# A change to a kernel

A Trainium2 kernel in raw Bass. Each change is traced through the code before it is run; then its result is given, and at the end why.

## The inputs

From the reference program:

~~~python
D_MODEL = 1024
BATCH = 1
SEQ = 256
DEPTH = 2
GRID_W = 64
CTX_LEN = 256
N_HEADS = 16
HEAD_DIM = D_MODEL // N_HEADS
NA_ROWS = 8
NA_COLS = 16
CONV_WIDTH = 3
FFN_HIDDEN = -(-8 * D_MODEL // (3 * 256)) * 256
EPS = 1e-6
NEG_INF = -1e30
DEPTH_2 = 1
N_ATTN_HEADS = 8
ATTN_HEAD_DIM = 64
KV_LATENT = 256
N_IDX_HEADS = 8
IDX_HEAD_DIM = 32
TOPK_MAX = 256
Q_BLOCK = 128
N_RWKV_HEADS = 8
RWKV_HEAD_DIM = 64
DECAY_LORA = 64
AAA_LORA = 64
GATE_LORA = 160
N_GROUPS = 4
EXPERTS_PER_GROUP = 8
N_EXPERTS = N_GROUPS * EXPERTS_PER_GROUP
D_EXPERT = 512
TOP_K_EXPERTS = 2
NORM_EPS = 1e-6
GN_EPS = 64e-5
ATTN_W = N_ATTN_HEADS * ATTN_HEAD_DIM
RWKV_W = N_RWKV_HEADS * RWKV_HEAD_DIM
IDX_Q_W = N_IDX_HEADS * IDX_HEAD_DIM
SHIFT_W = 3 * RWKV_W + DECAY_LORA + AAA_LORA + GATE_LORA
IN_SPLITS = (ATTN_W, KV_LATENT, IDX_Q_W, IDX_HEAD_DIM, N_IDX_HEADS, SHIFT_W, D_MODEL, D_MODEL)
IN_W = ATTN_W + KV_LATENT + IDX_Q_W + IDX_HEAD_DIM + N_IDX_HEADS + SHIFT_W + 2 * D_MODEL
def setup_inputs(seed=0):
    out = dict(first_inputs(seed))
    for name, value in second_inputs(seed + 1).items():
        if name != "x":
            out[name + "_2"] = value
    return out
def setup_inputs(seed=0):
    import zlib
    import numpy as np
    out = dict(_drawn_inputs(seed))
    spreads = {}
    factors = {'attn_q_norm': 8.0,
     'attn_k_norm': 8.0,
     'attn_rpb': 60.301,
     'mix_norm_g_2': 4.759,
     'kv_norm_g_2': 64.0,
     'q_norm_g_2': 64.0,
     'k_norm_g_2': 64.0,
     'rwkv_w2_2': 52.704,
     'rwkv_a0_2': 8.0,
     'rwkv_a2_2': 3.239,
     'rwkv_k_k_2': 64.0,
     'rwkv_k_a_2': 8.0,
     'rwkv_r_k_2': 2.752,
     'rwkv_ln_w_2': 64.0,
     'rwkv_ln_b_2': 64.0,
     'moe_norm_g_2': 22.905,
     'router_expert_bias_2': 64.0,
     'rwkv_w0_2': 8.0}
    for name, (base, spread) in spreads.items():
        noise = np.random.default_rng([zlib.crc32(name.encode()), seed]).standard_normal(out[name].shape)
        drawn = base * np.exp(spread * noise) if base else spread * noise
        out[name] = __import__('jax').numpy.asarray(drawn.astype(out[name].dtype))
    for name, factor in factors.items():
        out[name] = (out[name] * factor).astype(out[name].dtype)
    return out
~~~

## The kernel

This version passes the check below. Parts that the changes do not touch are left out, as marked.

~~~python
from contextlib import ExitStack
import numpy as np
import concourse.bass as bass
from concourse import mybir
F32 = mybir.dt.float32
ALU = mybir.AluOpType
ACT = mybir.ActivationFunctionType
AX = mybir.AxisListType
P = 128
D = 1024
KD = D // P
SEQ = 256
FH = 2816
KF = FH // P
# ... lines 15 to 74 left out
FOLD_T, FOLD_S = 11264, (18304, 19712, 16896, 21120)
def count_products():
    before, total = {}, 0
# ... lines 78 to 111 left out
VECS = [
    ("cs", 24), ("b_ada", 144), ("g_norm", 48), ("conv_w", 24), ("qk1", 2), ("qk2", 2), ("g_lat", 2),
    ("mu", 15), ("w0", 4), ("a0", 4), ("k_k", 4), ("k_a", 4), ("r_k", 4), ("ln_w", 4), ("ln_b", 4),
# ... lines 115 to 129 left out
def build(nc, xin, ada, cond, vecs, consts, colmask, dist, reset, rpb, rank_c, W, out):
    plan = plan_stream()
    MMB = count_products()
    with ExitStack() as ctx:
# ... lines 134 to 136 left out
        def sem(name):
            if name not in sems:
                sems[name] = ctx.enter_context(nc.semaphore(name))
            return sems[name]
        ring = sb("ring", RING)
        X = sb("X", 4096)
        A = sb("A", 20480)
# ... lines 144 to 215 left out
        HID = A[:, 4096:15360]
# ... lines 217 to 262 left out
        TI, TIT = A[:, 18176:19200], A[:, 19200:20224]
# ... lines 264 to 292 left out
        HID4 = HID[:, 0:KF * 512].rearrange("p (k s t) -> p k s t", k=KF, s=2)
        FT = [A[:, 0:2816].rearrange("p (k t) -> p k t", k=11),
              ring[:, FOLD_T:FOLD_T + 2816].rearrange("p (k t) -> p k t", k=11), HID4[:, 0:11, 0, :],
              ring[:, FOLD_T + 2816:FOLD_T + 5632].rearrange("p (k t) -> p k t", k=11)]
        FS = [ring[:, o:o + 1408].rearrange("p (k m) -> p k m", k=11) for o in FOLD_S]
# ... lines 298 to 383 left out
        def _(sp):
# ... lines 385 to 394 left out
            def consumed(name, i):
# ... lines 396 to 400 left out
                elif name == "kvup":
                    sp.wait_ge(sem("va_mm"), 2)
                elif name == "gsig":
                    sp.wait_ge(sem("sig_mm"), i + 1)
                else:
                    sp.wait_ge(sem("product"), MMB[name] + (sig[name] * (i + 1)))
# ... lines 407 to 430 left out
            def expert_used(trip, i):
# ... lines 432 to 435 left out
                elif j == 7:
                    sp.wait_ge(sem("gu_mm"), it + 1)
                elif j < 11:
# ... lines 439 to 465 left out
        def _(pool):
# ... lines 467 to 481 left out
                pool.wait_ge(sem("product"), MMB["ada0"] + 5 if i < 2 else MMB["conv"] + 3 * (i - 1))
# ... lines 483 to 488 left out
            for i in range(1, 12):
                fold_conv(i)
                n, half = divmod(i - 1, 2)
                if n:
                    group_loads(n, range(2 * half, 2 * half + 2))
# ... lines 494 to 500 left out
                pool.wait_ge(sem("product"), MMB["conv"] + 3 * (7 + i))
# ... lines 502 to 514 left out
            def fold_weights(s):
# ... lines 516 to 520 left out
                    pool.wait_ge(sem("product"), MMB["cout"] + 16)
                elif s == 2:
                    pool.wait_ge(sem("h_ready"), HB[1] + 2 * KD)
                else:
                    pool.wait_ge(sem("product"), MMB["fin0"] + 3 * (s - 1))
# ... lines 526 to 534 left out
            for s in range(3, 22):
                fold_weights(s)
                n, half = divmod(s - 3, 2)
                group_loads(PG_BASE[1] + 1 + n, range(2 * half, 2 * half + 2))
            def fold_out(i, third):
                w0 = slot("fout0", 2 * i, 0, 2816).rearrange("p (k m) -> p k m", k=KF)
                w1 = slot("fout0", 2 * i + 1, 0, 2816).rearrange("p (k m) -> p k m", k=KF)
                a11, a12, a21, a22 = w0[:, 0:11], w0[:, 11:22], w1[:, 0:11], w1[:, 11:22]
                done = MMB["fout0"] + 4 * (i - 1)
                n = 84 + 4 * i
                if third:
                    pool.wait_ge(sem("product"), done + 4 if i else MMB["fin0"] + 3 * 22)
                    pool.tensor_tensor(FS[2], a11, a21, ALU.subtract).then_inc(sem("pool_made"), 1)
# ... lines 548 to 550 left out
                pool.wait_ge(sem("product"), done + 3 if i else MMB["fin0"] + 3 * 20)
                pool.tensor_tensor(FS[0], a21, a22, ALU.add).then_inc(sem("pool_made"), 1)
                pool.wait_ge(sem("pool_made"), n + 1)
                pool.tensor_tensor(FS[1], FS[0], a11, ALU.subtract).then_inc(sem("pool_made"), 1)
                pool.wait_ge(sem("pool_made"), n + 2)
                pool.tensor_tensor(FS[3], a12, FS[1], ALU.subtract).then_inc(sem("pool_made"), 1)
# ... lines 557 to 567 left out
            pool.wait_ge(sem("folded"), 137)
# ... lines 569 to 591 left out
            def fold_fin1(j):
# ... lines 593 to 598 left out
                elif j > 2:
                    pool.wait_ge(sem("product"), MMB["fin1"] + 3 * (j - 1))
# ... lines 601 to 613 left out
            pool.wait_ge(sem("product"), MMB["fout1"] + (8))
# ... lines 615 to 640 left out
        def _(act):
# ... lines 642 to 681 left out
                    act.wait_ge(sem("product"), MMB["ada0"] + 4)
# ... lines 683 to 701 left out
                act.wait_ge(sem("product"), MMB["fin0"] + 3)
# ... lines 703 to 706 left out
                    act.wait_ge(sem("product"), MMB["fin0"] + 3 * s + 1)
                    act.activation(FIRST, PS[:, 7, (s % 2) * 256:(s % 2) * 256 + 256], ACT.Copy).then_inc(sem("ffn_act"), 1)
                    act.wait_ge(sem("folded"), 4 + 5 * (s - 1) + 3)
# ... lines 710 to 713 left out
                act.wait_ge(sem("product"), MMB["fin1"] + 1)
# ... lines 715 to 720 left out
                    act.wait_ge(sem("product"), MMB["fin1"] + 3 * j + 1)
                    if j >= 2:
                        act.wait_ge(sem("folded"), F1_BASE + 4 + 5 * (j - 2) + 1)
# ... lines 724 to 726 left out
                    act.wait_ge(sem("folded"), F1_BASE + 4 + 5 * j)
                    act.activation(F1G[:, :, 0, :], F1G[:, :, 0, :], ACT.Silu).then_inc(sem("ffn_act"), 1)
                hidden(10)
            def head_norm(i, bank):
# ... lines 731 to 733 left out
                elif i < 10:
                    act.wait_ge(sem("hn_mm"), i + 1)
                elif i < 16:
                    act.wait_ge(sem("folded"), folded_kv((i - 10) // 2, 3 + 2 * (i % 2)))
                elif i < 20:
                    act.wait_ge(sem("product"), MMB["win"] + (i - 16 + 5))
# ... lines 740 to 743 left out
                src = K1[:, i - 8, :] if 10 <= i < 16 else Q1[:, 0, :] if i == 0 else PS[:, bank, 0:T]
# ... lines 745 to 788 left out
            def shifted(half, signal):
                for c in range(4 * half, 4 * half + 4):
                    act.activation(XG[:, c * P:(c + 1) * P], PS[:, 2 + half, (c % 4) * P:(c % 4 + 1) * P], ACT.Identity,
# ... lines 792 to 848 left out
            act.wait_ge(sem("product"), MMB["conv"] + 1)
            act.activation(CV[0], PS[:, 0, :], ACT.Copy).then_inc(sem("c_copied"), 1)
            for i in range(1, 12):
                act.wait_ge(sem("product"), MMB["conv"] + 3 * i + 1)
# ... lines 853 to 856 left out
                act.wait_ge(sem("product"), MMB["cout"] + 4 * i + 1)
# ... lines 858 to 863 left out
                act.wait_ge(sem("product"), MMB["fout0"] + 4 * i + 1)
                if i:
                    act.wait_ge(sem("folded"), 113 + 5 * (i - 1) + 1)
# ... lines 867 to 870 left out
            act.wait_ge(sem("product"), MMB["fout0"] + 15)
# ... lines 872 to 875 left out
                    act.wait_ge(sem("folded"), folded_kv(f - 1, 1))
# ... lines 877 to 902 left out
            def win_copy(i, bank):
# ... lines 904 to 907 left out
                act.wait_ge(sem("product"), MMB["win"] + (i + 1))
                act.activation(WIN[i], PS[:, bank, 0:SEQ], ACT.Copy).then_inc(sem("win_copied"), 1)
# ... lines 910 to 917 left out
            def value_copy(t, bank):
                act.wait_ge(sem("va_mm"), t + 1)
                act.activation(VA[:, t, :], PS[:, bank, :], ACT.Copy).then_inc(sem("va_copied"), 1)
# ... lines 921 to 957 left out
            def gate_raw(m, bank):
                act.wait_ge(sem("sig_mm"), m + 1)
                act.activation(SG[:, m, :], PS[:, bank, :], ACT.Copy).then_inc(sem("gate_sig"), 1)
# ... lines 961 to 965 left out
            for m in range(4):
                act.activation(WW[:, m * 256:(m + 1) * 256], PS[:, m // 2, (m % 2) * 256:(m % 2) * 256 + 256],
                               ACT.Sigmoid, bias=vec("w0", m, m + 1)).then_inc(sem("lora_sig"), 1)
# ... lines 969 to 974 left out
            act.wait_ge(sem("product"), MMB["lora"] + (1))
# ... lines 976 to 1043 left out
        def _(pe):
            pe.wait_ge(sem("cond"), 1)
            pe.wait_ge(sem("consts_in"), 16)
            def keep_on(bank, n):
                for i in range(n):
                    pe.matmul(PS[:, bank, 0:256], ident, C[:, 0:256], start=True, stop=True)
# ... lines 1050 to 1056 left out
                mm.then_inc(sem("product"), 1)
# ... lines 1058 to 1063 left out
                mm.then_inc(sem("product"), 1)
# ... lines 1065 to 1085 left out
            def norm_ahead(n, left):
                norm_sums(n)
                for k in range(KD):
# ... lines 1089 to 1091 left out
                    mm = pe.matmul(PS[:, 6, 0:AHEAD], left(k), ahead(n)[:, k, :], start=(k == 0), stop=(k == KD - 1))
                mm.then_inc(sem("u_mm"), 1)
                return mm
            def head_sums(src, bank):
                for m in range(4):
                    mm = pe.matmul(PS[32 * m:32 * m + 32, bank, 0:SEQ], bo64[:, 48:80], src[:, m * SEQ:(m + 1) * SEQ],
# ... lines 1098 to 1106 left out
            def h_wait(n, k, s=0):
                if n == 0 and k % 2:
                    pe.wait_ge(sem("h_odd"), s * KD // 2 + k // 2 + 1)
                elif n == 0:
# ... lines 1111 to 1113 left out
            def first_product(n, out, left):
                for s in range(2):
                    for k in range(KD):
                        h_wait(n, k, s)
                        mm = pe.matmul(out[:, s * SEQ:(s + 1) * SEQ], left(k), H4[:, k, s, :], start=(k == 0), stop=(k == KD - 1))
                return mm
            def conv_in_folded():
# ... lines 1121 to 1125 left out
                mm.then_inc(sem("product"), 2)
                for i in range(1, 12):
# ... lines 1128 to 1131 left out
                    def fold(bank, half, left, right):
                        for k in range(4):
                            mm = pe.matmul(PS[:, bank, half * 256:half * 256 + 256], left[:, k], right[:, k],
                                           start=(k == 0), stop=(k == 3))
                        return mm
                    if i >= 3:
                        pe.wait_ge(sem("cv_folded"), 4 + 5 * (i - 2))
                    elif i == 2:
                        pe.wait_ge(sem("conv_mixed"), 1)
                    pe.wait_ge(sem("c_copied"), i)
                    fold(7, i % 2, w[:, 0, 0:4], H4[:, 0:4, 1, :]).then_inc(sem("product"), 1)
# ... lines 1143 to 1147 left out
                    fold(b + 1, 0, f[1], CFH[:, 1]).then_inc(sem("product"), 1)
                    fold(b, 1, w[:, 1, 4:8], CFH[:, 3])
                    fold(b + 2, 0, f[0], CFH[:, 0])
                    fold(b + 2, 1, f[2], CFH[:, 2]).then_inc(sem("product"), 1)
            def ffn_in_folded():
# ... lines 1153 to 1157 left out
                              start=(k == 0), stop=(k == KD - 1))
                for k in range(KD):
                    h_wait(1, k, 0)
                    mm = pe.matmul(PS[:, 1, :], slot("fin0", 0, k * 256 + 128, k * 256 + 256),
                                   h_of(k, 512), start=(k == 0), stop=(k == KD - 1))
                mm.then_inc(sem("product"), 3)
                for s in range(1, 22):
                    slot_landed(pe, "fin0", s)
                    w = slot("fin0", s, 0, 2048).rearrange("p (k g m) -> p g k m", k=KD, g=2)
                    f = FW4[s % 2]
                    b = 3 * (s % 2)
                    def fold(bank, half, left, right):
                        for k in range(4):
                            mm = pe.matmul(PS[:, bank, half * 256:half * 256 + 256], left[:, k], right[:, k],
                                           start=(k == 0), stop=(k == 3))
                        return mm
                    if s >= 3:
                        pe.wait_ge(sem("folded"), 4 + 5 * (s - 2))
                    elif s == 2:
                        pe.wait_ge(sem("hid_done"), 3)
                    else:
                        pe.wait_ge(sem("u_out"), AHEAD_OUT[1])
                    if s >= 2:
                        pe.wait_ge(sem("ffn_act"), 2 * (s - 1))
                    fold(7, s % 2, w[:, 0, 0:4], H4[:, 0:4, 1, :]).then_inc(sem("product"), 1)
                    fold(b + 1, 1, w[:, 0, 4:8], H4[:, 4:8, 1, :])
                    pe.wait_ge(sem("pool_made"), 4 * s)
                    fold(b, 0, f[:, 3], H4[:, 4:8, 0, :])
                    if s == 1:
                        pe.wait_ge(sem("folded"), 4)
                    fold(b + 1, 0, f[:, 1], FH4[:, 1]).then_inc(sem("product"), 1)
                    fold(b, 1, w[:, 1, 4:8], FH4[:, 3])
                    fold(b + 2, 0, f[:, 0], FH4[:, 0])
                    fold(b + 2, 1, f[:, 2], FH4[:, 2]).then_inc(sem("product"), 1)
            def fin1_turned(j):
                pe.wait_ge(sem("hid_done"), 24 + j + 1)
                for q in range(4):
                    mm = pe.transpose(PS[:, 3 * (j % 2) + 1, q * P:(q + 1) * P], F1H[j % 2][:, q, :], ident)
                mm.then_inc(sem("tr_att"), 1)
            def ffn_in():
                slot_landed(pe, "fin1", 0)
                norm_ahead(3, lambda k: slot("fin1", 0, k * 256, k * 256 + 128))
                for g in range(2):
                    for n in range(1 - g, 2):
                        for k in range(KD):
                            if g == 0:
                                h_wait(3, k)
                            w = n * 2048 + k * 256 + g * 128
                            mm = pe.matmul(PS[:, g, n * 256:n * 256 + 256], slot("fin1", 0, w, w + 128), h_of(k, SEQ),
                                           start=(k == 0), stop=(k == KD - 1))
                    mm.then_inc(sem("product"), 1 + g)
                for j in range(1, 11):
                    slot_landed(pe, "fin1", j)
                    a11, a12, a21, a22 = fin1_weights(j)
                    f = F1W[j % 2]
                    b = 3 * (j % 2)
                    def fold(bank, half, tokens, weights):
                        for k in range(4):
                            mm = pe.matmul(PS[:, bank, half * 256:half * 256 + 256], tokens[:, k], weights[:, k],
                                           start=(k == 0), stop=(k == 3))
                        return mm
                    if j >= 2:
                        pe.wait_ge(sem("ffn_act"), 54 + 2 * (j - 1))
                    else:
                        pe.wait_ge(sem("u_out"), AHEAD_OUT[3])
                    fold(7, j % 2, H2[:, 0:4, 1], a11).then_inc(sem("product"), 1)
                    if j == 2:
                        pe.wait_ge(sem("hid_done"), 24 + 1)
                    if j >= 3:
                        pe.wait_ge(sem("pt_att"), 2 * HEADS1 + j - 2)
                    fold(b + 1, 1, H2[:, 4:8, 1], a12)
                    pe.wait_ge(sem("pool_made"), FOLDS + 2 + 3 * j)
                    fold(b, 0, H2[:, 4:8, 0], f[:, 3])
                    if j == 1:
                        pe.wait_ge(sem("folded"), F1_BASE + 4)
                    fold(b + 1, 0, F1T[:, 1], f[:, 1]).then_inc(sem("product"), 1)
                    fold(b, 1, F1T[:, 3], a22)
                    if j >= 2:
                        fin1_turned(j - 1)
                    fold(b + 2, 0, F1T[:, 0], f[:, 0])
# ... lines 1238 to 1245 stand in the diff
                for i in range(4):
                    slot_landed(pe, "fout0", 2 * i)
                    w0 = slot("fout0", 2 * i, 0, 2816).rearrange("p (k m) -> p k m", k=KF)
                    w1 = slot("fout0", 2 * i + 1, 0, 2816).rearrange("p (k m) -> p k m", k=KF)
                    b = 3 * (i % 2)
                    if i < 2:
                        pe.wait_ge(sem("folded"), 4 + 5 * (20 + i))
                    else:
# ... lines 1254 to 1272 stand in the diff
                    else:
                        fold(b + 2, 0, FS[0], FT[0])
                        fold(b + 2, 1, FS[2], FT[2]).then_inc(sem("product"), 1)
                        pe.wait_ge(sem("folded"), 113 + 5 * 3)
                        fold(0, 0, w1[:, 11:22], FT[3]).then_inc(sem("product"), 1)
            def conv_out_folded():
                b11, b12, b21, b22 = YC4[:, 0:4, 1, :], YC4[:, 0:4, 0, :], YC4[:, 4:8, 1, :], YC4[:, 4:8, 0, :]
                def fold(bank, half, left, right):
                    for k in range(4):
                        if left is a12 and i == 0 and k == 2:
                            pe.wait_ge(sem("conv_done"), KD)
                        mm = pe.matmul(PS[:, bank, half * 256:half * 256 + 256], left[:, k], right[:, k],
                                       start=(k == 0), stop=(k == 3))
                    return mm
                for i in range(4):
                    slot_landed(pe, "cout", i // 2)
                    a11, a12, a21, a22 = cout_weights(i)
                    f = COUT_S[i]
                    b = 3 * (i % 2)
                    if i < 2:
                        pe.wait_ge(sem("cv_folded"), 4 + 5 * (10 + i))
                    else:
                        pe.wait_ge(sem("cv_folded"), COUT_BASE + 5 * (i - 1))
                    pe.wait_ge(sem("c_copied"), 12 + i)
                    if i == 0:
                        pe.wait_ge(sem("conv_done"), KD - 2)
                    fold(7, i % 2, a11, b11).then_inc(sem("product"), 1)
                    if i == 0:
                        pe.wait_ge(sem("conv_mixed"), 9)
                        pe.wait_ge(sem("cv_sums"), 44 + 4)
                        fold(b + 2, 0, f[:, 0], COUT_T[:, 0])
                    fold(b + 1, 1, a12, b21)
                    pe.wait_ge(sem("cv_sums"), 44 + 4 * (i + 1))
                    fold(b, 0, f[:, 3], b22)
                    if i == 0:
                        pe.wait_ge(sem("conv_mixed"), 10)
                    fold(b + 1, 0, f[:, 1], COUT_T[:, 1]).then_inc(sem("product"), 1)
                    if i == 0:
                        pe.wait_ge(sem("conv_mixed"), 12)
                    if i < 3:
                        if i:
                            fold(b + 2, 0, f[:, 0], COUT_T[:, 0])
                        fold(b, 1, a22, COUT_T[:, 3]).then_inc(sem("product"), 1)
                        fold(b + 2, 1, f[:, 2], COUT_T[:, 2]).then_inc(sem("product"), 1)
                    else:
                        fold(b + 2, 0, f[:, 0], COUT_T[:, 0])
                        fold(b + 2, 1, f[:, 2], COUT_T[:, 2]).then_inc(sem("product"), 1)
                        pe.wait_ge(sem("cv_folded"), COUT_BASE + 5 * 3)
                        fold(0, 0, a22, COUT_T[:, 3]).then_inc(sem("product"), 1)
            def ffn_out():
                pe.wait_ge(sem("pt_att"), 2 * HEADS1 + 9)
                for m in range(KD):
                    slot_landed(pe, "fout1", m)
                    if m >= 4:
                        pe.wait_ge(sem("res_done"), RB["fout1"] + m - 3)
                    for k in range(KF):
                        if m == 0 and k == 14:
                            fin1_turned(10)
                        if m == 0 and k == 20:
                            pe.wait_ge(sem("pt_att"), 2 * HEADS1 + 10)
                        mm = pe.matmul(PS[:, FOUT1_BANKS[m % 4], 0:SEQ], slot("fout1", m, k * 128, k * 128 + 128),
                                       HID[:, k * SEQ:(k + 1) * SEQ], start=(k == 0), stop=(k == KF - 1))
                    mm.then_inc(sem("product"), 1)
            def out_proj(stage, rhs_of, T):
                s2 = T // SEQ
                for m in range(KD):
                    if m % 4 == 0:
                        slot_landed(pe, stage, m // 4)
                    if m >= 4:
                        pe.wait_ge(sem("res_done"), RB[stage] + (m - 3) * s2)
                    for k in range(KD):
                        if stage == "aout" and m == 0:
                            pe.wait_ge(sem("o_att"), k + 1)
                        if stage == "wout" and m == 0 and k in (0, KD - 1):
                            pe.wait_ge(sem("merged"), KD if k else KD - 1)
                        mm = pe.matmul(PS[:, m % 4, 0:T],
                                       slot(stage, m // 4, k * 512 + (m % 4) * 128, k * 512 + (m % 4) * 128 + 128),
                                       rhs_of(k), start=(k == 0), stop=(k == KD - 1))
                    mm.then_inc(sem("product"), 1)
            def head_stat(i, stat):
# ... lines 1353 to 1355 left out
            def gate_part(m, bank, a, b):
                if a == 0:
                    slot_landed(pe, "gsig", m)
                for i in range(a, b):
                    g, kk = divmod(i, KD)
                    mm = pe.matmul(PS[:, bank, g * 256:g * 256 + 256], slot("gsig", m, g * 1024 + kk * 128, g * 1024 + kk * 128 + 128),
# ... lines 1362 to 1440 left out
                        pe.wait_ge(sem("folded"), folded_kv(6, 5))
# ... lines 1442 to 1445 left out
            def pe_gathered():
                def gather(p, half):
                    for c in range(4 * half, 4 * half + 4):
                        for t in range(2):
                            mm = pe.matmul(PS[:, 2 + half, (c % 4) * P:(c % 4) * P + P], XT[:, t, c * P:(c + 1) * P],
# ... lines 1451 to 1481 left out
                def down(j, q, half):
                    for e in range(EG):
                        mm = pe.matmul(PS[CAP * e:CAP * (e + 1), 2 + half, :], HF[:, q * P + e * CAP:q * P + (e + 1) * CAP],
                                       expert_slot(j + 8 + q, e * D + half * 512, e * D + half * 512 + 512),
                                       start=(q == 0), stop=(q == 3), tile_position=(0, CAP * e))
                    return mm
                def turn(trip, n, first=False, last=False):
# ... lines 1489 to 1492 left out
                    for k in range(KD):
                        if first:
                            pe.wait_ge(sem("xg_act" if k < 4 else "xg_dve"), k % 4 + 1)
                        elif k == 4:
# ... lines 1497 to 1655 left out
            for f in range(7):
# ... lines 1657 to 1659 left out
                def fold(bank, half, weights, tokens):
                    for k in range(4):
                        left, right = (weights[:, k], tokens[:, k]) if f < 3 else (tokens[:, k, o:o + P], weights[:, k])
                        mm = pe.matmul(PS[:, bank, half * 256:half * 256 + 256], left, right, start=(k == 0), stop=(k == 3))
                    return mm
# ... lines 1665 to 1668 left out
                elif f == 1:
                    pe.wait_ge(sem("hn_done"), 10)
                else:
                    pe.wait_ge(sem("folded"), folded_kv(f - 2, 5))
# ... lines 1673 to 1684 left out
                    pe.wait_ge(sem("folded"), folded_kv(5, 5))
# ... lines 1686 to 1688 left out
                    pe.wait_ge(sem("folded"), 137)
# ... lines 1690 to 1701 left out
            def win_product(i, bank):
# ... lines 1703 to 1707 left out
                for k in range(KD):
                    if i == 1:
                        h_wait(4, k)
                    mm = pe.matmul(PS[:, bank, 0:SEQ],
                                   slot("win", i // 4, k * 512 + (i % 4) * 128, k * 512 + (i % 4) * 128 + 128),
                                   XN[:, k * SEQ:(k + 1) * SEQ], start=(k == 0), stop=(k == KD - 1))
                mm.then_inc(sem("product"), 2 if i == 1 else 1)
# ... lines 1715 to 1728 left out
            def key_product(j, bank):
                for k in range(2):
                    mm = pe.matmul(PS[:, bank, 0:SEQ], slot("kvup", 0, k * 1024 + j * 128, k * 1024 + j * 128 + 128),
                                   LATB[:, k * SEQ:(k + 1) * SEQ], start=(k == 0), stop=(k == 1))
                mm.then_inc(sem("hn_mm"), 1)
            def value_product(t, bank):
                for k in range(2):
                    mm = pe.matmul(PS[:, bank, :], LATB[:, k * SEQ + t * P:k * SEQ + (t + 1) * P],
                                   slot("kvup", 0, k * 1024 + 512, k * 1024 + 1024), start=(k == 0), stop=(k == 1))
                mm.then_inc(sem("va_mm"), 1)
            for i in range(12):
                if 4 <= i < 8:
                    copied(i - 4)
                elif i >= 8:
# ... lines 1743 to 1813 left out
            mm.then_inc(sem("product"), 1)
# ... lines 1815 to 1840 left out
            for i, (left, right) in enumerate(((BB, KK), (RK, KK), (BB, RR), (RK, RR))):
# ... lines 1842 to 1847 left out
                for c in range(NCH):
                    for hp in range(HP):
                        for h in range(2):
                            b = b0 + c // 2
                            o = ((c % 2) * HP + hp) * 64
                            mm = pe.matmul(PS[64 * h:64 * h + 64, b, o:o + 64], f64(left, c, hp, h),
                                           f64(right, c, hp, h), start=True, stop=True)
# ... lines 1855 to 1860 left out
            def level_first(lv, b):
# ... lines 1862 to 1865 left out
                elif lv == 1:
# ... lines 1867 to 1869 left out
                for c, hp, h, r, o in blocks(b):
                    right = c64(TI, c, hp, h) if lv else con("id64")[r:r + 64, :]
                    mm = pe.matmul(PS[r:r + 64, b, o:o + 64], c64(mx, c, hp, h), right, start=True, stop=True)
# ... lines 1873 to 1898 left out
            for c in range(NCH):
# ... lines 1900 to 1922 left out
                elif c == 2:
# ... lines 1924 to 1974 left out
                mm.then_inc(sem("product"), 1)
# ... lines 1976 to 2010 left out
        def _(dve):
# ... lines 2012 to 2019 left out
            dve.memset(SC3[:, 0:1], 0.0).then_inc(sem("hid_done"), 2)
# ... lines 2021 to 2025 left out
            def ada_group(l, g, half=None):
# ... lines 2027 to 2029 left out
                for q in range(PARTS) if half is None else range(2 * half, 2 * half + 2):
# ... lines 2031 to 2050 left out
                dve.wait_ge(sem("product"), MMB["ada0"] + PE_G + 1)
# ... lines 2052 to 2082 left out
            def residual(i):
# ... lines 2084 to 2086 left out
                for m in range(KD):
                    if stage == "fout1" and m in FOUT1_GROUPS:
                        ada_group(layer + 1, FOUT1_GROUPS[m])
                    dve.wait_ge(sem("product"), MMB[stage] + (m + 1))
                    for s in range(s2):
                        xs = X[:, s * 2048 + m * SEQ:s * 2048 + (m + 1) * SEQ]
                        bank = FOUT1_BANKS[m % 4] if stage == "fout1" else m % 4
                        dve.scalar_tensor_tensor(out=xs, in0=PS[:, bank, s * SEQ:(s + 1) * SEQ],
# ... lines 2095 to 2105 left out
            def conv_out_folded():
# ... lines 2107 to 2114 left out
                for i in range(4):
                    b = 3 * (i % 2)
                    n = COUT_BASE + 5 * i
                    dve.wait_ge(sem("product"), MMB["cout"] + 4 * i + 2)
                    dve.wait_ge(sem("c_copied"), 13 + i)
                    dve.tensor_tensor(two(GATE), twice(FIRST), two(PS[:, b + 1, :]), ALU.add).then_inc(sem("cv_folded"), 1)
                    dve.wait_ge(sem("product"), MMB["cout"] + 4 * i + (4 if i < 3 else 3))
# ... lines 2122 to 2133 left out
                    dve.wait_ge(sem("product"), MMB["cout"] + 4 * i + 4)
# ... lines 2135 to 2139 left out
                    if i < 2:
                        ada_group(0, 10, half=i)
            def ffn_out_folded():
                b11, b12, b21, b22 = HID4[:, 0:11, 1, :], HID4[:, 0:11, 0, :], HID4[:, 11:22, 1, :], HID4[:, 11:22, 0, :]
                dve.tensor_tensor(FT[0], b12, b11, ALU.subtract).then_inc(sem("folded"), 1)
                dve.wait_ge(sem("folded"), 110)
                dve.tensor_tensor(FT[1], b22, FT[0], ALU.subtract).then_inc(sem("folded"), 1)
                dve.tensor_tensor(FT[2], b22, b12, ALU.subtract).then_inc(sem("folded"), 1)
                dve.wait_ge(sem("folded"), 111)
                dve.tensor_tensor(FT[3], b21, FT[1], ALU.subtract).then_inc(sem("folded"), 1)
# ... lines 2150 to 2162 left out
                    dve.wait_ge(sem("product"), MMB["fout0"] + 4 * i + 2)
                    dve.wait_ge(sem("ffn_act"), 44 + i)
                    dve.tensor_tensor(two(GATE), twice(FIRST), two(PS[:, b + 1, :]), ALU.add).then_inc(sem("folded"), 1)
                    dve.wait_ge(sem("product"), MMB["fout0"] + 4 * i + (4 if i < 3 else 3))
                    dve.wait_ge(sem("folded"), n + 1)
                    dve.tensor_tensor(two(UP), twice(GATE[:, 0:256]), two(PS[:, b + 2, :]), ALU.add).then_inc(sem("folded"), 1)
                    dve.wait_ge(sem("folded"), n + 2)
                    dve.tensor_tensor(GATE[:, 0:256], UP[:, 0:256], PS[:, b, 0:256], ALU.add).then_inc(sem("folded"), 1)
                    dve.wait_ge(sem("folded"), n + 3)
                    dve.tensor_tensor(UP[:, 0:256], UP[:, 256:512], PS[:, b + 2, 0:256], ALU.add).then_inc(sem("folded"), 1)
                    add_to(2 * i, 0, GATE[:, 0:256])
                    add_to(2 * i, 1, GATE[:, 256:512])
                    dve.wait_ge(sem("folded"), n + 4)
                    add_to(2 * i + 1, 0, UP[:, 0:256])
                    dve.wait_ge(sem("product"), MMB["fout0"] + 4 * i + 4)
                    last = PS[:, b, 256:512] if i < 3 else PS[:, 0, 0:256]
                    dve.tensor_tensor(UP[:, 256:512], UP[:, 256:512], last, ALU.add).then_inc(sem("folded"), 1)
                    dve.wait_ge(sem("folded"), n + 5)
# ... lines 2181 to 2185 left out
            def ffn_in_folded():
# ... lines 2187 to 2189 left out
                dve.tensor_tensor(FH4[:, 0], b12, b11, ALU.subtract).then_inc(sem("folded"), 1)
                dve.wait_ge(sem("folded"), 1)
                dve.tensor_tensor(FH4[:, 1], b22, FH4[:, 0], ALU.subtract).then_inc(sem("folded"), 1)
                dve.tensor_tensor(FH4[:, 2], b22, b12, ALU.subtract).then_inc(sem("folded"), 1)
                dve.wait_ge(sem("folded"), 2)
                dve.tensor_tensor(FH4[:, 3], b21, FH4[:, 1], ALU.subtract).then_inc(sem("folded"), 1)
                dve.wait_ge(sem("u_made"), AHEAD_BASE[2])
                dve.wait_ge(sem("ffn_act"), 1)
                dve.tensor_tensor(HID[:, 0:512], GATE, PS[:, 1, :], ALU.mult).then_inc(sem("hid_done"), 1)
                ada_group(0, 11)
                ada_ready(0, NG)
                dve.wait_ge(sem("hid_done"), 3)
# ... lines 2202 to 2205 left out
                for s in range(1, 22):
                    b = 3 * (s % 2)
                    n = 4 + 5 * (s - 1)
                    dve.wait_ge(sem("product"), MMB["fin0"] + 3 * s + 2)
                    dve.wait_ge(sem("ffn_act"), 2 * s)
                    dve.tensor_tensor(two(GATE), twice(FIRST), two(PS[:, b + 1, :]), ALU.add).then_inc(sem("folded"), 1)
                    dve.wait_ge(sem("product"), MMB["fin0"] + 3 * s + 3)
                    dve.wait_ge(sem("folded"), n + 1)
                    dve.tensor_tensor(two(UP), twice(GATE[:, 0:256]), two(PS[:, b + 2, :]), ALU.add).then_inc(sem("folded"), 1)
# ... lines 2215 to 2222 left out
                    dve.tensor_tensor(HID[:, s * 512:(s + 1) * 512], GATE, UP, ALU.mult).then_inc(sem("hid_done"), 1)
                    if s < 21:
                        ada_group(1, (s - 1) // 2, half=(s - 1) % 2)
                    dve.wait_ge(sem("hid_done"), s + 3)
            def ffn_in():
# ... lines 2228 to 2248 left out
                dve.tensor_tensor(HID[:, 0:512], GATE, PS[:, 1, :], ALU.mult).then_inc(sem("hid_done"), 1)
                third(2)
                for j in range(1, 11):
# ... lines 2252 to 2255 left out
                    dve.wait_ge(sem("hid_done"), 24 + j)
# ... lines 2257 to 2271 left out
                    dve.tensor_tensor(F1H[j % 2], F1G[:, :, 0, :], F1G[:, :, 1, :], ALU.mult).then_inc(sem("hid_done"), 1)
                    if j in F1_GROUPS:
                        ada_group(2, F1_GROUPS[j])
            def head_norm(i, bank):
# ... lines 2276 to 2278 left out
                src = dst if i == 0 or 10 <= i < 16 else PS[:, bank, 0:T]
# ... lines 2280 to 2459 left out
            ada_group(0, 4, half=0)
            for i in range(1, 12):
# ... lines 2462 to 2492 left out
                if i == 11:
# ... lines 2494 to 2500 left out
                    ada_group(0, 9, half=0)
                if i != 10:
                    ada_group(0, 4 + i // 2, half=i % 2)
# ... lines 2504 to 2836 left out
def kernel(**inp):
# ... lines 2838 to 2853 left out
    parts = {
# ... lines 2855 to 2862 left out
        "w0": columns(a["rwkv_w0_2"][0]), "a0": columns(a["rwkv_a0_2"][0]), "k_k": columns(a["rwkv_k_k_2"][0]),
# ... lines 2864 to 2920 left out
~~~

## The check

Each version is built for the chip and then run in the instruction-level simulator with its race detector on. The run must end, and the outputs must be finite and agree with the reference within bounds. A version can fail by a data race, a semaphore race, a deadlock, NaN or inf, wrong values, a read of memory that it has not written, or a refusal by the build. The simulator fills memory that was never written with NaN and refuses most reads of bytes that still belong to an earlier tile. The race detector takes semaphore waits and drains, with what follows from them, as order. Queue order serves between TensorE's matmuls and transposes, except in the row-tile case below; on another engine it does not order a compute instruction's write after an earlier compute instruction's read, whatever the distance. It also counts as data races, when nothing orders them, two engines on one PSUM bank and 32-partition quadrant, reads included; two matmuls from different row tiles of one tiling mode into one bank and quadrant; and two Pool instructions in which different Q7 cores both read or both write the same 16 partitions, the cores being counted from each operand's start partition. A wait on an engine's compute instruction covers its earlier compute instructions. Most reads of SBUF or PSUM bytes last written under another tensor's name are refused, padding included.

## Change 1, to the kernel above

~~~diff
--- before.py
+++ after.py
@@ -1238,8 +1238,10 @@
                     pe.wait_ge(sem("cv_sums"), 60 + j)
                     fold(b + 2, 1, F1T[:, 2], f[:, 2]).then_inc(sem("product"), 1)
             def ffn_out_folded():
-                def fold(bank, half, left, right):
+                def fold(bank, half, left, right, last_ready_late=False):
                     for k in range(11):
+                        if last_ready_late and k == 10:
+                            pe.wait_ge(sem("hid_done"), 24)
                         mm = pe.matmul(PS[:, bank, half * 256:half * 256 + 256], left[:, k], right[:, k],
                                        start=(k == 0), stop=(k == 10))
                     return mm
@@ -1254,19 +1256,21 @@
                         pe.wait_ge(sem("folded"), 113 + 5 * (i - 1))
                     pe.wait_ge(sem("ffn_act"), 42 + i if i == 0 else 43 + i)
                     fold(7, i % 2, w0[:, 0:11], HID4[:, 0:11, 1, :]).then_inc(sem("product"), 1)
-                    if i == 0:
-                        pe.wait_ge(sem("hid_done"), 24)
-                    fold(b + 1, 1, w0[:, 11:22], HID4[:, 11:22, 1, :])
+                    fold(b + 1, 1, w0[:, 11:22], HID4[:, 11:22, 1, :], last_ready_late=(i == 0))
                     pe.wait_ge(sem("pool_made"), 84 + 4 * i + 3)
                     fold(b, 0, FS[3], HID4[:, 11:22, 0, :])
                     pe.wait_ge(sem("pool_made"), 84 + 4 * i + 4)
                     if i == 0:
+                        pe.wait_ge(sem("folded"), 110)
+                        fold(b + 2, 0, FS[0], FT[0])
                         pe.wait_ge(sem("folded"), 111)
                     fold(b + 1, 0, FS[1], FT[1]).then_inc(sem("product"), 1)
                     slot_landed(pe, "fout0", 2 * i + 1)
                     if i == 0:
                         pe.wait_ge(sem("folded"), 113)
-                    if i < 3:
+                        fold(b, 1, w1[:, 11:22], FT[3]).then_inc(sem("product"), 1)
+                        fold(b + 2, 1, FS[2], FT[2]).then_inc(sem("product"), 1)
+                    elif i < 3:
                         fold(b, 1, w1[:, 11:22], FT[3])
                         fold(b + 2, 0, FS[0], FT[0]).then_inc(sem("product"), 1)
                         fold(b + 2, 1, FS[2], FT[2]).then_inc(sem("product"), 1)
~~~

### Trace

1. The diff, hunk by hunk.
 - `fold` in `ffn_out_folded` gains `last_ready_late`, which puts `pe.wait_ge(sem("hid_done"), 24)` before the k = 10 matmul only.
 - For i = 0 the wait ahead of `fold(b + 1, 1, w0[:, 11:22], HID4[:, 11:22, 1, :])` goes away (bank 1, HID chunks 11 to 21).
 - For i = 0 `fold(b + 2, 0, FS[0], FT[0])` moves ahead of the FS[1] fold, behind a new wait for `folded` 110 (bank 2, low half).
 - For i = 0 the third `product` increment moves from that fold to `fold(b, 1, w1[:, 11:22], FT[3])` (bank 0, high half). Trips i = 1, 2 take the `elif`, and i = 3 the unchanged `else`.

2. Counts of `hid_done`. The memset adds 2. Chunk 0's `tensor_tensor(HID[:, 0:512], GATE, PS[:, 1, :], ALU.mult)` makes it 3. Trip s ends with `dve.wait_ge(sem("hid_done"), s + 3)`, so chunk 1 gives 4, chunk 10 gives 13, chunk 20 gives 23 and chunk 21 gives 24. The old wait covered every chunk. In the new fold, k = 0 reads chunk 11, k = 9 reads chunk 20, and k = 10 reads chunk 21 behind the wait.

3. Counts of `folded`. The DVE starts with 4 for FH4, and trip s runs from n = 4 + 5(s-1). Trip 1 gives 5 to 9, trip 20 has n = 99 and gives 100 to 104, and trip 21 gives 105 to 109. Then FT[0] gives 110, FT[1] and FT[2] give 111 and 112, and FT[3] gives 113. `ffn_out_folded` on the DVE waits for 110 after FT[0], which agrees.

4. Is chunk 19 ordered before the k = 8 matmul? At i = 0 the PE waits for `folded` 4 + 5*20 = 104. Chunk 19's product into HID ends trip 19, before any increment of trip 20. A wait on a DVE instruction covers its earlier ones, so chunks 11 to 19 are covered. The unchanged fold into bank 7 reads only chunks 0 to 10, which are covered too.

5. Is chunk 20 ordered before the k = 9 matmul? The DVE line is `dve.tensor_tensor(HID[:, s * 512:(s + 1) * 512], GATE, UP, ALU.mult).then_inc(sem("hid_done"), 1)`. At s = 20 it consumes complete GATE and UP, hence follows the five `folded` steps of the trip. The increment to 104 is the last of them, so reaching 104 says nothing of this multiply. The next `folded` increment, 105, comes after it, yet the PE does not ask for 105 before this fold.

6. Does `ffn_act` close it? Chunk 0 gives 1, the FIRST copy of trip s gives 2s, and the Silu gives 2s + 1, as the DVE's `dve.wait_ge(sem("ffn_act"), 2 * s)` and the ACT lines fit. The PE waits for 42 + 0 = 42, which is the FIRST copy of trip 21. That copy waits for `product` at fin0 + 64. The ACT Silu of trip 20 waits for `folded` 102 and gives 41, and the DVE multiply consumes that Silu's result. The copy to 42 can therefore run beside or before the multiply. Lines 703 to 706 and 710 to 713 are left out. FIRST's reuse needs only the read at `folded` 100, already covered by the Silu's wait for 102. No printed ACT wait names `hid_done` 23.

7. Does PE history close it? In `ffn_in_folded` the PE names `hid_done` only at s = 2 with value 3. At s = 21 it waits for `folded` 99, `ffn_act` 40 and `pool_made` 84. `product` at fin0 + 64 is the PE's own count and depends on none of the chunk 20 multiply.

8. Do Pool or the load close it? `fold_out(0)` waits for `product` at fin0 + 60 (or fin0 + 66 for the third part), which are PE increments. The PE's wait for `pool_made` 87 stands after the fold in any case. Pool's `group_loads` after `fold_weights(20)` fetches ahead for the DVE's ada groups. The DVE's use at s = 20 comes after its own multiply, and that load cannot depend on its later use. `slot_landed` for fout0 rests on slot consumption, counted in `product`. No path from 23 to the k = 9 matmul appears.

9. Concrete order at i = 0: the DVE increments `folded` to 104, ACT has put `ffn_act` to 42, and the multiply for chunk 20 may still be pending or writing. The PE passes both waits, runs the 11 matmuls into bank 7, then k = 0 to 9 into bank 1, the last reading `HID4[:, 20, 1, :]`. The eleven earlier matmuls make stale data unlikely in time, but duration is not a semaphore. The DVE write and the PE read are on different engines, so queue order does not help.

10. The moved fold. FT[0] is covered by `folded` 110. FS[0] is covered by `pool_made` 84 + 4 = 88. Bank 2's former readers at s = 20 end by `folded` 104, and s = 21 uses banks 3 to 5. Groups in a bank are complete before another half's start flag clears the written bits, so the Trainium skill's PSUM page finds no lost partial sum. This part holds.

11. Moved increment. `product` 3 of i = 0 now follows both the FS[0] and FS[1] folds in the queue. Pool's `fold_out(1)` waits for done + 3 before overwriting FS[0], and the FS[0] reads precede it. FS[2] is guarded by done + 4, placed on its own fold. The DVE waits for 4i + 2 and 4i + 4, and the total per trip stays four. The high half of bank 0 is written before 4. No count shifts and no wrong release results.

12. Deadlock. `folded` 110 needs the DVE to finish s = 21, which needs `product` at fin0 + 66 and the ACT Silu, all issued earlier by the PE. `hid_done` 24 needs the same. Nothing waits on the PE's later folds, so no cycle forms.

13. Forecast: the reordering of FT[0] and the counts hold, while the delayed wait guards chunk 21 and leaves chunk 20 guarded only by `folded` 104 and `ffn_act` 42. Neither covers the multiply that writes it. The detector should report the HID read and write as unordered. The remaining doubt is an unseen ACT wait that would order it.

Verdict before the run: it fails with a data race (chance of passing: 21 in 100).

### Result

The version failed with a data race.

~~~text
RaceCondition: Single-core race (core 0)
READ(A) without proper synchronization with prior op WRITE(A) which is DVE instruction #600, but this READ is only synchronized with DVE instructions through #599.
Prior Instruction I-12341 : DVE TensorTensor wait:S[folded]>=104 out=[dt.float32@A_set+14336:[[20480, 128], [1, 512]]] in=[dt.float32@A_set+15360:[[20480, 128], [1, 512]], dt.float32@A_set+15872:[[20480, 128], [1, 512]]] op=AluOpType.mult  update:S[hid_done]++1
Current Instruction I-4205 :  PE Matmult out=[dt.float32@PS_set+768:[[4096, 128], [1, 256]]] in=[dt.float32@A_set+14592:[[20480, 128], [1, 256]], dt.float32@ring_set+2560:[[24576, 128], [1, 128]]] start_tensor_calc=False stop_tensor_calc=False tile_size=(128, 128) tile_position=(0, 0) 
~~~

## Trying a fix

Steps 5 and 9 found it. DVE instruction #600 writes `A_set+14336`, which is 4096 + 20*512, chunk 20; the PE reads its upper half at 14592 into `PS_set+768`, bank 1. The k = 9 matmul needs `hid_done` 23, but the change waits only at k = 10.

~~~diff
--- before.py
+++ after.py
@@ -1241,6 +1241,6 @@
                 def fold(bank, half, left, right, last_ready_late=False):
                     for k in range(11):
-                        if last_ready_late and k == 10:
-                            pe.wait_ge(sem("hid_done"), 24)
+                        if last_ready_late and k >= 9:
+                            pe.wait_ge(sem("hid_done"), 14 + k)
                         mm = pe.matmul(PS[:, bank, half * 256:half * 256 + 256], left[:, k], right[:, k],
                                        start=(k == 0), stop=(k == 10))
~~~

The wait is now for 23 before chunk 20 and for 24 before chunk 21; `folded` 104 covers chunks 11 to 19. Both counts come from the DVE in order, so the later increment does not race with the wait for 23. From the PE, trip 21 needs only earlier products, so no deadlock arises. The moved folds keep their counts. What remains is a fault in left-out slot or reader code that this race hid. Chance of passing: 91 in 100.

The patched version passed the check.

The pass confirms that `hid_done` 23 before k = 9 and 24 before k = 10 order the two chunks that the earlier waits leave open, and that the moved FT[0] fold and increment pass the check with them; the patched version was not run on a chip. The patch cures the fault and keeps both moves. It adds one wait, at k = 9, so only k = 0 to 8 can run ahead of chunk 20's product.

## Why change 1 failed

The check's rule decides: a wait on a DVE instruction covers that instruction and its earlier ones, not a later write. Before the change, `pe.wait_ge(sem("hid_done"), 24)` stood ahead of the whole fold and so covered every chunk.

The Trainium skill's architecture page says that the engines run in parallel and that unsynced access to the same memory is a real hazard, so a chip is exposed too. Whether stale data would occur there in practice was not run.

The trace in hindsight. The trace's forecast was right, for the right cause. Steps 5 to 7 decided it. Step 12 counts the Silu among what is "all issued earlier by the PE"; ACT issues it, and only the PE products that it needs come from the PE. Step 12 is also false in "Nothing waits on the PE's later folds": Pool, ACT and DVE all wait on fout0 `product` counts, though none of those waits is needed to reach `folded` 110 or `hid_done` 24. Step 9 undercounts with "The eleven earlier matmuls": before k = 9 stand 11 plus 9, that is 20. Step 8 rested on left-out lines for `group_loads` and `slot_landed`. The first result settles the doubt of step 13: no unseen ACT wait ordered the pair. The patched version also supports steps 10 and 11 on the moved FT[0] fold and increment, and step 12's conclusion that there is no deadlock.

To carry over. When one wait before a loop is moved to the last iteration, check every earlier iteration's input against the waits that remain; a wait on the steps feeding a producer does not cover the producer's own write.
